# A change to a kernel

A Trainium2 kernel in raw Bass. Each change is traced through the code before it is run; then its result is given, and at the end why.

## The inputs

From the reference program:

~~~python
D_MODEL = 1024
BATCH = 1
SEQ = 256
DEPTH = 2
PLE_DIM = 256
DIFF_HEADS = 8
DIFF_HEAD_DIM = 64
DIFF_V_DIM = 2 * DIFF_HEAD_DIM
MLA_HEADS = 8
MLA_Q_RANK = 384
MLA_KV_RANK = 256
MLA_NOPE_DIM = 64
MLA_ROPE_DIM = 32
MLA_V_DIM = 64
ROPE_THETA = 10000.0
REL_BUCKETS = 32
REL_MAX_DIST = 128
DENSE_FF = 2816
N_EXPERTS = 8
TOP_K = 2
EXPERT_FF = 3584
EXPERT_BLOCK = 128
Q_BLOCK = 128
EPS = 1e-5
DEEPNORM_ALPHA = (2.0 * DEPTH) ** 0.25
DEEPNORM_BETA = (8.0 * DEPTH) ** -0.25
N_DENSE = (DEPTH + 1) // 2
N_MOE = DEPTH // 2
DIFF_Q_COLS = DIFF_HEADS * 2 * DIFF_HEAD_DIM
DIFF_K_COLS = DIFF_HEADS * 2 * DIFF_HEAD_DIM
DIFF_V_COLS = DIFF_HEADS * DIFF_V_DIM
GATE_COLS = 2 * D_MODEL
IN_SIZES = (DIFF_Q_COLS, DIFF_K_COLS, DIFF_V_COLS, MLA_Q_RANK, MLA_KV_RANK, MLA_ROPE_DIM, GATE_COLS)
IN_SPLIT_IDX = [sum(IN_SIZES[:j + 1]) for j in range(len(IN_SIZES) - 1)]
IN_COLS = sum(IN_SIZES)
D_FF = 2816
A_CHUNK = 128
A_GROUPS = 4
A_GROUP_DIM = 128
B_WINDOW = 128
C_HEADS = 4
def setup_inputs(seed=0):
    out = dict(first_inputs(seed))
    for name, value in second_inputs(seed + 1).items():
        if name != "x":
            out[name + "_2"] = value
    return out
def setup_inputs(seed=0):
    import zlib
    import numpy as np
    out = dict(_drawn_inputs(seed))
    spreads = {}
    factors = {'mla_kv_norm_g': 3.198, 'attn_sinks_2': 3.117, 'b_gate': 4.577}
    for name, (base, spread) in spreads.items():
        noise = np.random.default_rng([zlib.crc32(name.encode()), seed]).standard_normal(out[name].shape)
        drawn = base * np.exp(spread * noise) if base else spread * noise
        out[name] = __import__('jax').numpy.asarray(drawn.astype(out[name].dtype))
    for name, factor in factors.items():
        out[name] = (out[name] * factor).astype(out[name].dtype)
    return out
~~~

## The kernel

This version passes the check below. Parts that the changes do not touch are left out, as marked.

~~~python
import math
from contextlib import ExitStack
import numpy as np
import concourse.bass as bass
from concourse import mybir
F32 = mybir.dt.float32
I32 = mybir.dt.int32
U32 = mybir.dt.uint32
ALU = mybir.AluOpType
ACT = mybir.ActivationFunctionType
AX = mybir.AxisListType.X
P = 128
# ... lines 13 to 20 left out
DENSE_FF, EXPERT_FF, EXPERTS = 2816, 3584, 8
# ... lines 22 to 68 left out
CAP = 3 * SEQ * 2 // EXPERTS // 2
SMALL_CAP = 5 * SEQ * 2 // EXPERTS // 4
FULL = 3
MIDDLE = 2
MIDDLE_CAP = 11 * SEQ * 2 // EXPERTS // 8
TIERS = ((0, MIDDLE, CAP), (MIDDLE, FULL, MIDDLE_CAP), (FULL, EXPERTS - 1, SMALL_CAP), (EXPERTS - 1, EXPERTS, SMALL_CAP))
# ... lines 75 to 143 left out
class Signal:
    def __init__(self, sem, per):
        self.sem, self.per = sem, per
    def by(self, layer, n=None):
        return self.sem, layer * self.per + (self.per if n is None else n)
# ... lines 149 to 153 left out
def build(nc, a, out):
    with ExitStack() as ctx:
# ... lines 156 to 340 left out
        def _(sp):
            def load(c, turns, source, words=GEMM):
                if not (isinstance(turns, int) and c + SLOTS * turns < SLOTS):
# ... lines 344 to 471 left out
        def _(pe):
# ... lines 473 to 518 left out
            def network(which, c0, turns, begin=None, finish=None):
                def whole_unit():
# ... lines 521 to 523 left out
                    for h in range(1 if begin is None else HALVES):
                        if begin is not None:
                            begin(h)
                        tokens = slice(0, SEQ) if begin is None else slice(h * P, (h + 1) * P)
                        for i in range(2):
                            if which > DENSE and h == 0 and i == 1:
                                pe.wait_ge(*ffn["taken"].by(which - 1))
                            for m in range(2):
                                if begin is not None and h == 0 and i == m == 1:
# ... lines 533 to 535 left out
                            if h == 1 or begin is None:
# ... lines 537 to 603 left out
                for name in ("P7", "P4"):
                    for p in range(last - 2, last + 1):
                        if name == "P4" and p == last and finish is not None:
# ... lines 607 to 622 left out
            def expert_rounds(e, up, down, ready=None):
                with pe.Fori(0, ROUNDS) as g:
                    for q in range(ROUND + 1):
                        if q < ROUND:
                            pe.wait_ge(expert_loaded[q], 16 * (ROUNDS * e + g + 1))
                            if q == 0 and ready is not None:
# ... lines 629 to 651 left out
            def expert_result(e, following=None):
                for h in range(HALVES):
                    m = pe.transpose(psum[0:CAP, 6 + h, 4 * CAP:4 * CAP + P], slots_hot[:, h, :], ident[:])
                m.then_inc(route["turned"].sem, 1)
                for n, copied in enumerate(("copied_act", "copied_dve")):
                    pe.wait_ge(*route[copied].by(e, 1))
                    for k in range(4):
                        m = pe.transpose(psum[0:CAP, n, k * P:(k + 1) * P], y_columns[:, 4 * n + k, :], ident[:])
                    m.then_inc(route["y_turned"].sem, 1)
                if following is not None:
                    gather(e + 1, following)
                pe.wait_ge(*route["copied_act"].by(e))
                pe.wait_ge(*route["copied_dve"].by(e))
                for h in range(HALVES):
                    for n in range(2):
                        m = pe.matmul(psum[:, 2 + 2 * h + n], tokens_hot[0:CAP, h, :], expert_rows[0:CAP, n * 512:(n + 1) * 512], start=True, stop=True)
                    m.then_inc(route["scattered"].sem, 1)
# ... lines 669 to 684 left out
            def half_rows(jobs, name, lhs, half, first, turns, early, late, within=None, where=1):
                for part, ready in enumerate((early, late)):
                    pe.wait_ge(*ready)
                    for n in range(2):
                        pe.wait_ge(*landed(first + n, turns))
                        if part == 1 and n == where and within is not None:
# ... lines 691 to 704 left out
            for l in range(LAYERS):
# ... lines 706 to 908 left out
                else:
# ... lines 910 to 912 left out
                    with pe.If(most <= CAP):
                        gather(0, CAP)
                        for first, last, tokens in TIERS[:-1]:
                            with pe.Fori(first, last) as e:
                                expert_rounds(e, lambda q: chosen_up(q, tokens), lambda q: chosen_down(q, tokens), route["columns"])
                                expert_result(e, tokens)
                        e, _, tokens = TIERS[-1]
                        expert_rounds(e, lambda q: chosen_up(q, tokens), lambda q: chosen_down(q, tokens), route["columns"])
                        expert_result(e)
# ... lines 922 to 924 left out
            for l in range(LAYERS):
# ... lines 926 to 945 left out
                def begin_network(name, n):
                    def begin(h):
                        if h is None:
# ... lines 949 to 1089 left out
        def _(act):
# ... lines 1091 to 1118 left out
            def expert_result(e):
                act.wait_ge(expert_used, EXPERT_UNITS * (e + 1))
                nc.scalar.copy(y_columns[:, 0:4, :], psum[:, 4, 0:4 * CAP].rearrange("p (k t) -> p k t", k=4)).then_inc(route["copied_act"].sem, 1)
                act.wait_ge(*route["y_turned"].by(e, 1))
                nc.scalar.copy(expert_rows[0:CAP, 0:512], psum[0:CAP, 0]).then_inc(route["copied_act"].sem, 1)
# ... lines 1124 to 1139 left out
            for l in range(LAYERS):
# ... lines 1141 to 1226 left out
                else:
                    act.wait_ge(*once["slotted"].by(0))
                    most = act.value_load(busiest[0:1, 0:1], min_val=0, max_val=SEQ)
                    with act.If(most <= CAP):
                        gathered_columns(0)
                        for first, last, tokens in TIERS[:-1]:
                            with act.Fori(first, last) as e:
                                expert_silus(e, tokens)
                                expert_result(e)
                                gathered_columns(e + 1)
                        e, _, tokens = TIERS[-1]
                        expert_silus(e, tokens)
                        expert_result(e)
# ... lines 1240 to 1329 left out
        def _(dve):
# ... lines 1331 to 1403 left out
                dve.wait_ge(*ffn["gated"].by(which, p + 2))
                if p > 3:
                    dve.wait_ge(*ffn["paired"].by(which, p - 3))
                v.tensor_tensor(t[:, 0], b[:, 0, hi], b[:, 0, lo], ALU.subtract).then_inc(ffn["down_sum"].sem, 1)
                v.tensor_tensor(hs[:, 0], first[:, P:SEQ], second[:, P:SEQ], ALU.add).then_inc(ffn["down_sum"].sem, 1)
                v.tensor_tensor(t[:, 2], b[:, 1, hi], b[:, 0, hi], ALU.subtract).then_inc(ffn["down_sum"].sem, 1)
                v.tensor_tensor(hs[:, 2], first[:, 0:P], first[:, P:SEQ], ALU.subtract).then_inc(ffn["down_sum"].sem, 1)
                dve.wait_ge(*ffn["down_sum"].by(which, done + 2))
                v.tensor_tensor(t[:, 1], b[:, 1, hi], t[:, 0], ALU.subtract).then_inc(ffn["down_sum"].sem, 1)
                v.tensor_tensor(hs[:, 1], hs[:, 0], first[:, 0:P], ALU.subtract).then_inc(ffn["down_sum"].sem, 1)
                dve.wait_ge(*ffn["down_sum"].by(which, done + 6))
                v.tensor_tensor(t[:, 3], t[:, 1], b[:, 1, lo], ALU.subtract).then_inc(ffn["down_sum"].sem, 1)
                v.tensor_tensor(hs[:, 3], second[:, 0:P], hs[:, 1], ALU.subtract).then_inc(ffn["down_sum"].sem, 1)
            def network_tiles(which, c0, turns):
                sum_tokens(which)
                sum_weights(which, c0, turns, 2, range(4))
                for i in range(2):
                    dve.wait_ge(*ffn["silu"].by(which, i + 1))
                    v.tensor_tensor(hidden[:, i, :], silus[0][:, i, :], psum[:, whole_unit_bank(which) + i, SEQ:2 * SEQ], ALU.mult).then_inc(ffn["gated"].sem, 1)
                for u in range(1, FFN_STEPS):
                    fold(which, c0, turns, u)
                    if u + 2 < FFN_STEPS:
                        sum_weights(which, c0, turns, u + 2, range(4))
                    gate_unit(which, u)
                    if u == FFN_STEPS - 2:
                        sum_pair(which, c0, turns, 0)
                        sum_pair(which, c0, turns, 1)
                for p in range(2, FFN_STEPS):
                    sum_pair(which, c0, turns, p)
            def scaled_add(o, x, scale):
                if scale == 1.0:
                    m = v.tensor_tensor(o, x, o, ALU.add)
                else:
                    m = v.scalar_tensor_tensor(out=o, in0=x, scalar=scale, in1=o, op0=ALU.mult, op1=ALU.add)
                m.then_inc(ffn["taken"].sem, 1)
            def add_half(which, h, place, scale, part=None):
                P6, P5, P2, P3, P7, P4 = (psum[:, bank] for bank in (3, 4, 0, 5, 1, 7))
                u2, u4, u3, last, p1 = (result_sum[:, j] for j in range(5))
                low, high = place[:, h, 0:512], place[:, h, 512:]
                if h == 0:
                    dve.wait_ge(*ffn["silu"].by(which))
                    scaled_add(low, p1, scale)
                    dve.wait_ge(*ffn["summed"].by(which, 2))
                    v.tensor_tensor(u2, p1, P6, ALU.add).then_inc(ffn["taken"].sem, 1)
                    dve.wait_ge(*ffn["summed"].by(which, 3))
                    dve.wait_ge(*ffn["taken"].by(which, 2))
                    v.tensor_tensor(u4, u2, P5, ALU.add).then_inc(ffn["taken"].sem, 1)
                    dve.wait_ge(*ffn["summed"].by(which, 4))
                    scaled_add(low, P2, scale)
                    dve.wait_ge(*ffn["summed"].by(which, 5))
                    dve.wait_ge(*ffn["taken"].by(which, 3))
                    v.tensor_tensor(last, u4, P3, ALU.add).then_inc(ffn["taken"].sem, 1)
                    dve.wait_ge(*ffn["taken"].by(which, 5))
                    scaled_add(high, last, scale)
                elif part != 1:
                    dve.wait_ge(*ffn["summed"].by(which, 6))
                    v.tensor_tensor(u3, u2, P7, ALU.add).then_inc(ffn["taken"].sem, 1)
                    dve.wait_ge(*ffn["taken"].by(which, 7))
                    v.tensor_tensor(last, u3, P5, ALU.add).then_inc(ffn["taken"].sem, 1)
                    dve.wait_ge(*ffn["taken"].by(which, 8))
                    scaled_add(high, last, scale)
                if h == 1 and part != 0:
                    dve.wait_ge(*ffn["summed"].by(which, 7))
                    v.tensor_tensor(u4, u3, P4, ALU.subtract).then_inc(ffn["taken"].sem, 1)
                    dve.wait_ge(*ffn["taken"].by(which, 10))
                    scaled_add(low, u4, scale)
            def map_slots(slots):
                slot_number = router[:, KT * EXPERTS + EXPERTS + 2 * P:]
                for h in range(HALVES):
                    v.tensor_scalar(slots_hot[:, h, :], slot_number[:, 0:CAP], slots(h), None, ALU.is_equal).then_inc(route["hot"].sem, 1)
            def clear_accumulators(width, n):
                v.memset(psum[:, 4:4 + n, 0:width], 0.0).then_inc(route["cleared"].sem, 1)
            def expert_tiles(e, tokens, apart):
                with dve.Fori(0, ROUNDS) as g:
                    for q in range(ROUND):
                        dve.wait_ge(*moe["silu"].by(e, ROUND * g + q + 1))
                        v.tensor_tensor(hT[:, q % 4, 0:tokens], sil[:, q % 2, 0:tokens], psum[:, q % 4, apart:apart + tokens], ALU.mult).then_inc(moe["gated"].sem, 1)
                dve.wait_ge(expert_used, EXPERT_UNITS * (e + 1))
            def add_result(e, bank, h):
                for n in range(2):
                    part = R[:, h, 512 * n:512 * n + 512]
                    v.scalar_tensor_tensor(out=part, in0=psum[:, bank + 2 * h + n], scalar=pick_of[:, h, bass.ds(e, 1)],
                                           in1=part, op0=ALU.mult, op1=ALU.add).then_inc(moe["taken"].sem, 1)
            def expert_result(e):
# ... lines 1488 to 1494 stand in the diff
                dve.wait_ge(*route["scattered"].by(e, 1))
                add_result(e, 2, 0)
            def expert_second(e):
                dve.wait_ge(*route["scattered"].by(e, 2))
                add_result(e, 2, 1)
            dve.wait_ge(start_loaded, 16 * START_LOADS)
            v.memset(stat[:, 255:256], 0.0).then_inc(ffn["folded"].sem, FOLDS_AHEAD)
            v.tensor_copy(pos, positions).then_inc(once["setup"].sem, 1)
            v.tensor_tensor(lambdas[:, :, 0, :], lambdas[:, :, 0, :], lambdas[:, :, 1, :], ALU.mult).then_inc(once["setup"].sem, 1)
            dve.wait_ge(once["setup"].sem, 2)
            v.tensor_reduce(lam_work[:, 0:2 * LAYERS], lambdas[:, :, 0, :], AX, ALU.add).then_inc(once["lam_sum"].sem, 1)
            for h in range(HALVES):
                v.tensor_scalar(angle[:, 0, h], inv_freq, pos[:, SEQ + h:SEQ + h + 1], None, ALU.mult).then_inc(once["setup"].sem, 1)
            dve.wait_ge(once["setup"].sem, 4)
            for q in range(2):
                v.tensor_scalar(angle[:, 1 + q], angle[:, 0], 0.5 / math.pi, 0.25 * q, ALU.mult, ALU.add).then_inc(once["setup"].sem, 1)
            dve.wait_ge(once["setup"].sem, 6)
            for sign in (MAGIC, -MAGIC):
                v.tensor_scalar(angle[:, 1:3], angle[:, 1:3], sign, None, ALU.add).then_inc(once["setup"].sem, 1)
                dve.wait_ge(once["setup"].sem, 7 + (sign < 0))
            for part, term in enumerate(TWO_PI):
                for q in range(2):
                    v.scalar_tensor_tensor(out=angle[:, 3 + q], in0=angle[:, 1 + q], scalar=-term,
                                              in1=angle[:, 3 + q] if part else angle[:, 0], op0=ALU.mult, op1=ALU.add).then_inc(once["setup"].sem, 1)
                dve.wait_ge(once["setup"].sem, 10 + 2 * part)
            v.tensor_scalar(angle[:, 4], angle[:, 4], 0.5 * math.pi, None, ALU.add).then_inc(once["setup"].sem, 1)
            dve.wait_ge(once["setup"].sem, 15)
            v.tensor_scalar(angle[:, 3:5], angle[:, 3:5], PI_DOWN, -PI_DOWN, ALU.min, ALU.max).then_inc(once["setup"].sem, 1)
            v.tensor_scalar(past, pos[:, SEQ + HALVES:], block_tables[:, 2 * BLOCK_ROWS * HEADS:], None, ALU.subtract).then_inc(once["ind"].sem, 1)
            v.tensor_tensor(block_delta, block_tables[:, 0:BLOCK_ROWS * HEADS], block_tables[:, BLOCK_ROWS * HEADS:2 * BLOCK_ROWS * HEADS],
                            ALU.subtract).then_inc(once["ind"].sem, 1)
            def reach(r):
                if r < 2:
                    dve.wait_ge(*once["ind"].by(0, 2))
                else:
                    dve.wait_ge(*f["full"].by(0, JOBS1[0][f"bias{r // 2 - 1}"] + 1))
                for n in range(4):
                    for h, (lo, hi) in enumerate(((0, P), (P, MAP))):
                        at = h * GROUPS1 + 4 * r + n
                        v.tensor_scalar(reached[r % 2][:, n, lo:hi], pos[:, 0:hi - lo], past[:, at:at + 1], None, ALU.is_le).then_inc(once["ind"].sem, 1)
            def norm_half(l, n, h):
                dve.wait_ge(*s["rs"].by(l, 2 * n + h + 1))
                v.tensor_scalar(xn[:, h], X[:, h], rs[:, h:h + 1], None, ALU.mult).then_inc(s["n"].sem, 1)
            for l in range(LAYERS):
                J = JOBS1[l]
                def rotate(x1, x2, y1, y2, h, base, rotated):
                    if h:
                        dve.wait_ge(*f[rotated].by(l, 2))
                    for n, (x, t) in enumerate(((x1, 1), (x2, 0), (x1, 0), (x2, 1))):
                        t_ = trig[:, t, h].unsqueeze(1).broadcast_to([P, HEADS, HALF_ROPE])
                        v.tensor_tensor(rope_tmp[:, n], x, t_, ALU.mult).then_inc(f["rope_tmp"].sem, 1)
                    dve.wait_ge(*f["rope_tmp"].by(l, base + 4))
                    return ((y1, rope_tmp[:, 0], rope_tmp[:, 1], ALU.subtract), (y2, rope_tmp[:, 2], rope_tmp[:, 3], ALU.add))
                if l == 0:
                    for r in range(2 * BIAS_JOBS):
                        reach(r)
                    dve.wait_ge(*once["lam_exp"].by(0))
                    powers = lam_work[:, 4:4 + 2 * LAYERS].rearrange("p (l w) -> p l w", w=2)
                    v.tensor_tensor(neg_lambda, powers[:, :, 1], powers[:, :, 0], ALU.subtract).then_inc(once["setup"].sem, 1)
                    dve.wait_ge(once["setup"].sem, 17)
                    for n in range(LAYERS):
                        v.tensor_scalar(neg_lambda[:, n:n + 1], neg_lambda[:, n:n + 1], -LAM_INIT[n], None, ALU.add).then_inc(once["setup"].sem, 1)
                    dve.wait_ge(*once["setup"].by(0))
                dve.wait_ge(*f["latent_rs"].by(l))
                for n, (lo, hi) in enumerate(((0, Q_RANK), (Q_RANK, Q_RANK + KV_RANK))):
                    for h in range(HALVES):
                        v.tensor_scalar(latent[:, h, lo:hi], latent[:, h, lo:hi], rs[:, 2 * n + h:2 * n + h + 1], None, ALU.mult).then_inc(f["latent_n"].sem, 1)
                dve.wait_ge(*once["trig"].by(0))
                for h in range(HALVES):
                    lo = Q_RANK + KV_RANK
                    x1, x2 = (latent[:, h, lo + i:lo + i + HALF_ROPE].unsqueeze(1).broadcast_to([P, HEADS, HALF_ROPE]) for i in (0, HALF_ROPE))
                    y1, y2 = (kcat[:, h, :, NOPE + i:NOPE + i + HALF_ROPE] for i in (0, HALF_ROPE))
                    for y, t0_, t1_, op in rotate(x1, x2, y1, y2, h, 4 * h, "kcat"):
                        v.tensor_tensor(y, t0_, t1_, op).then_inc(f["kcat"].sem, 1)
                if l == 0:
                    dve.wait_ge(*once["bias_moved"].by(0))
                    for h in range(HEADS):
                        v.tensor_tensor(bias[:, h], bias[:, h], causal, ALU.add).then_inc(once["bias"].sem, 1)
                dve.wait_ge(*f["full"].by(l, J["cq_turn"] + 1))
                for k in range(3):
# ... lines 1575 to 1693 left out
                        dve.wait_ge(*ffn["taken"].by(DENSE, 11 if h else 6))
                        norm_front(1, h)
                        norm_back(1, h)
                    dve.wait_ge(*f["x"].by(l))
                else:
                    dve.wait_ge(*f["full"].by(l, J["route"] + 1))
                    v.tensor_copy(logit, pair(J, "route")[:, 0:HALVES * EXPERTS].rearrange("p (h e) -> p h e", h=HALVES)).then_inc(once["tops"].sem, 1)
                    dve.wait_ge(*once["tops"].by(0, 1))
                    for h in range(HALVES):
                        v.max(tops[:, h], logit[:, h]).then_inc(once["tops"].sem, 1)
                    dve.wait_ge(*once["tops"].by(0, 3))
                    for h in range(HALVES):
                        v.max_index(top_idx[:, h * 8:h * 8 + 8], tops[:, h], logit[:, h]).then_inc(once["tops"].sem, 1)
                    v.tensor_tensor(top_gate[:, :, 1:2], tops[:, :, 1:2], tops[:, :, 0:1], ALU.subtract).then_inc(once["tops"].sem, 1)
                    dve.wait_ge(*once["tops"].by(0, 5))
                    dve.wait_ge(*once["top_exp"].by(0))
                    v.tensor_copy(top_gate[:, :, 4:6], top_idx[:].rearrange("p (h e) -> p h e", h=HALVES)[:, :, 0:2]).then_inc(once["pick"].sem, 1)
                    v.tensor_scalar(top_gate[:, :, 1:2], top_gate[:, :, 0:1], 1.0, None, ALU.add).then_inc(once["pick"].sem, 1)
                    dve.wait_ge(*once["pick"].by(0, 2))
                    iota = router[:, KT * EXPERTS:KT * EXPERTS + EXPERTS]
                    for which, o in ((0, mask), (1, mask2)):
                        for h in range(HALVES):
                            v.tensor_scalar(o[:, h], iota, top_gate[:, h, 4 + which:5 + which], None, ALU.is_equal).then_inc(once["masked"].sem, 1)
                    dve.wait_ge(*once["masked"].by(0, 4))
                    v.tensor_tensor(mask, mask, mask2, ALU.add).then_inc(once["masked"].sem, 1)
                    dve.wait_ge(*once["masked"].by(0))
                    v.reciprocal(top_gate[:, :, 2:3], top_gate[:, :, 1:2]).then_inc(once["pick"].sem, 1)
                    dve.wait_ge(*once["pick"].by(0, 3))
                    v.tensor_tensor(top_gate[:, :, 3:4], top_gate[:, :, 0:1], top_gate[:, :, 2:3], ALU.mult).then_inc(once["pick"].sem, 1)
                    dve.wait_ge(*once["pick"].by(0, 4))
                    for h in range(HALVES):
                        for which, o in ((0, pick[:, h]), (1, logit[:, h])):
                            v.tensor_scalar(o, iota, top_gate[:, h, 4 + which:5 + which], top_gate[:, h, 2 + which:3 + which],
                                                   ALU.is_equal, ALU.mult).then_inc(once["pick"].sem, 1)
                    dve.wait_ge(*once["pick"].by(0, 8))
                    v.tensor_tensor(pick, pick, logit, ALU.add).then_inc(once["pick"].sem, 1)
                    dve.wait_ge(*f["full"].by(l, J["rank"] + 1))
                    o = pair(J, "rank")
                    ties, limits = (router[:, at:at + EXPERTS] for at in (KT * EXPERTS + EXPERTS + 3 * P, KT * EXPERTS + 2 * EXPERTS + 3 * P))
                    v.scalar_tensor_tensor(out=by_expert[:, 0:2], in0=o[:, 0:2 * EXPERTS].rearrange("p (h e) -> p h e", h=HALVES),
                                           scalar=1.0, in1=mask, op0=ALU.add, op1=ALU.mult).then_inc(once["slotted"].sem, 1)
                    v.tensor_copy(by_expert[:, 5], o[:, 2 * EXPERTS:3 * EXPERTS]).then_inc(once["slotted"].sem, 1)
                    v.tensor_copy(by_expert[:, 4], iota).then_inc(once["slotted"].sem, 1)
                    v.memset(in_order[:, :, EXPERTS:], 0.0).then_inc(once["slotted"].sem, 1)
                    dve.wait_ge(*once["slotted"].by(0, 2))
                    v.tensor_tensor(keys, by_expert[:, 5], ties, ALU.add).then_inc(once["slotted"].sem, 1)
                    map_slots(lambda h: by_expert[:, h, 0:1])
                    square = [P, EXPERTS, EXPERTS]
                    dve.wait_ge(*once["slotted"].by(0, 5))
                    v.tensor_tensor(greater, keys.unsqueeze(1).broadcast_to(square), keys.unsqueeze(2).broadcast_to(square), ALU.is_gt).then_inc(once["slotted"].sem, 1)
                    dve.wait_ge(*once["slotted"].by(0, 6))
                    v.tensor_reduce(places, greater, AX, ALU.add).then_inc(once["slotted"].sem, 1)
                    dve.wait_ge(*once["slotted"].by(0, 7))
                    v.tensor_tensor(placed, places.unsqueeze(1).broadcast_to(square), iota.unsqueeze(2).broadcast_to(square), ALU.is_equal).then_inc(once["slotted"].sem, 1)
                    dve.wait_ge(*once["slotted"].by(0, 8))
                    dve.wait_ge(*once["pick"].by(0, 9))
                    cube = [P, 6, EXPERTS, EXPERTS]
                    v.tensor_tensor(moved, by_expert.unsqueeze(2).broadcast_to(cube), placed.unsqueeze(1).broadcast_to(cube), ALU.mult).then_inc(once["slotted"].sem, 1)
                    dve.wait_ge(*once["slotted"].by(0, 9))
                    v.tensor_reduce(in_order[:, :, 0:EXPERTS], moved, AX, ALU.add).then_inc(once["slotted"].sem, 1)
                    dve.wait_ge(*once["slotted"].by(0, 10))
                    v.tensor_copy(expert_order[:], in_order[:, 4, 0:EXPERTS]).then_inc(once["slotted"].sem, 1)
                    v.tensor_tensor(keys, in_order[:, 5, 0:EXPERTS], limits, ALU.add).then_inc(once["slotted"].sem, 1)
                    dve.wait_ge(*once["slotted"].by(0, 12))
                    v.tensor_reduce(top_gate[:, 0, 0:1], keys, AX, ALU.max).then_inc(once["pick"].sem, 1)
                    dve.wait_ge(*once["pick"].by(0, 10))
                    v.tensor_copy(busiest[:], top_gate[:, 0, 0:1]).then_inc(once["slotted"].sem, 1)
                    for h in range(HALVES):
                        embed(h)
                    dve.wait_ge(*f["embedded"].by(l))
                    dve.wait_ge(*once["slotted"].by(0))
                    most = dve.value_load(busiest[0:1, 0:1], min_val=0, max_val=SEQ)
                    with dve.If(most <= CAP):
                        for first, last, tokens in TIERS[:-1]:
                            with dve.Fori(first, last) as e:
                                clear_accumulators(4 * CAP, 2)
                                expert_tiles(e, tokens, CAP)
                                expert_result(e)
                                expert_second(e)
                                dve.wait_ge(*moe["taken"].by(e))
                        e, _, tokens = TIERS[-1]
                        clear_accumulators(4 * CAP, 2)
                        expert_tiles(e, tokens, CAP)
                        expert_result(e)
                        dve.wait_ge(*moe["taken"].by(e, 2))
                        norm_front(1, 0)
                        norm_back(1, 0)
                        expert_second(e)
                    with dve.Else():
                        clear_accumulators(512, 4)
                        with dve.Fori(0, EXPERTS) as e:
                            expert_tiles(e, SEQ, SEQ)
                            for h in range(HALVES):
                                add_result(e, 4, h)
                            dve.wait_ge(*moe["taken"].by(e))
                            clear_accumulators(512, 4)
                        norm_front(1, 0)
                        norm_back(1, 0)
                    norm_half(0, 0, 0)
                    dve.wait_ge(*moe["taken"].by(EXPERTS - 1))
                    norm_stats(1, 1)
                    first_turn_in(0)
                    norm_scale(1, 1)
                    norm_back(1, 1)
                    sum_weights(1, BLOCK2, 0, 1, (0,))
                    norm_half(0, 0, 1)
                    sum_weights(1, BLOCK2, 0, 1, (1,))
                    first_turn_in(1)
                    sum_weights(1, BLOCK2, 0, 1, (2, 3))
            for l in range(LAYERS):
                J = JOBS2
                turns = l * (LAYER2 // SLOTS)
                def column(name, k, l=l):
                    at = l * N_COLS2 + COLS2[name] + k
                    return cols2[:, at:at + 1]
                def turn_in(name, h, l=l):
                    dve.wait_ge(*s["full"].by(l, J[f"{name}_turn{h}"] + 1))
                    for k in range(4 - 4 * h, KT - 4 * h):
                        v.tensor_scalar(xT[:, k, h * P:(h + 1) * P], pair(J, f"{name}_turn{h}")[:, k * P:(k + 1) * P], column(name, k, l), None,
                                        ALU.mult).then_inc(s["turned_dve"].sem, 1)
                dve.wait_ge(*s["turned_act"].by(l, 8))
                dve.wait_ge(*s["turned_dve"].by(l, 8))
                network_tiles(2 * l + 1, BLOCK2, turns)
                add_half(2 * l + 1, 0, X, 0.5)
                norm_half(l, 1, 0)
                add_half(2 * l + 1, 1, X, 0.5, 0)
                turn_in("mix", 0)
                add_half(2 * l + 1, 1, X, 0.5, 1)
                norm_half(l, 1, 1)
                turn_in("mix", 1)
                dve.wait_ge(*once["tables_loaded"].by(0))
                sinks = neg_sinks[:, l * 2 * HEADS:(l + 1) * 2 * HEADS]
                v.tensor_scalar(sinks, sinks, -1.0, None, ALU.mult).then_inc(once["sinks"].sem, 1)
                dve.wait_ge(*s["av_rs"].by(l))
                for h in range(HALVES):
                    v.tensor_scalar(v2[:, h], v2[:, h], rs[:, 4 + h:5 + h], None, ALU.mult).then_inc(s["av_n"].sem, 1)
                dve.wait_ge(*s["full"].by(l, J["b_kv"] + 1))
                for n in range(2):
                    here = slice(64 * n, 64 * n + 64)
                    v.tensor_copy(bkT[here, n, :], banks(J, "b_kv")[here, 0, 0:SEQ]).then_inc(s["bkv"].sem, 1)
                v.tensor_copy(bv, banks(J, "b_kv")[:, 1, 0:SEQ].rearrange("p (h c) -> p h c", h=2)).then_inc(s["bkv"].sem, 1)
                dve.wait_ge(*s["cq"].by(l))
                v.tensor_tensor(c_qw, c_qT[:, :, P:SEQ], q_decay, ALU.mult).then_inc(s["cqw"].sem, 1)
                dve.wait_ge(*s["full"].by(l, J["a_mix"] + 1))
                for g in range(A_GROUPS):
                    v.scalar_tensor_tensor(out=yaT[:, g].rearrange("p (h t) -> p h t", h=2),
                                                  in0=pair(J, "a_mix")[:, g * SEQ:(g + 1) * SEQ].rearrange("p (h t) -> p h t", h=2),
                                                  scalar=column("v_norm", g), in1=bs[:, g:g + 1, :].broadcast_to([P, 2, P]),
                                                  op0=ALU.mult, op1=ALU.add).then_inc(s["ya_tmp"].sem, 1)
                dve.wait_ge(*s["ya_tmp"].by(l))
                dve.wait_ge(*s["uT"].by(l))
                v.tensor_tensor(yaT, yaT, uT, ALU.mult).then_inc(s["yaT"].sem, 1)
                dve.wait_ge(*s["full"].by(l, J["c_krow"] + 1))
                v.tensor_tensor(c_kw, pair(J, "c_krow")[:, 0:512].rearrange("p (h d) -> p h d", h=C_HEADS),
                                       k_decay.unsqueeze(2).broadcast_to([P, C_HEADS, P]), ALU.mult).then_inc(s["ckw"].sem, 1)
                dve.wait_ge(once["sinks"].sem, l + 1)
                def maxima(i):
                    score_max(s, l, i, i % 2, J, lambda o, x, m: v.scalar_tensor_tensor(
                        out=o, in0=swa_dist, scalar=-(2.0 ** -(2 * i + m + 1)) * SWA_DIM ** 0.5, in1=x, op0=ALU.mult, op1=ALU.add))
                    at = l * 2 * HEADS + 4 * i
                    negs = neg_sinks[:, at:at + 4].rearrange("p (m b) -> p m b", m=2)
                    v.scalar_tensor_tensor(out=attv[:, i, NEGM], in0=attv[:, i, MAXS], scalar=-SWA_DIM ** -0.5, in1=negs,
                                           op0=ALU.mult, op1=ALU.min).then_inc(s["negated"].sem, 1)
                    dve.wait_ge(*s["negated"].by(l, i + 1))
                    v.tensor_tensor(attv[:, i, SINK], attv[:, i, NEGM], negs, ALU.subtract).then_inc(s["sink_diff"].sem, 1)
                def weigh(i):
                    dve.wait_ge(*s["exped"].by(l, 4 * i + 4))
# ... lines 1861 to 1953 left out
    before = np.where(q + P - k < P, q + P - k, -NEG)
# ... lines 1955 to 1994 left out
def arrange(i):
# ... lines 1996 to 2009 left out
    a = dict(
# ... lines 2011 to 2018 left out
        router=np.concatenate([tiles(i["router_w"][0]), repeated(np.arange(EXPERTS, dtype=np.float32)),
# ... lines 2020 to 2022 left out
                               repeated(np.repeat([float(CAP - tokens) for _, _, tokens in TIERS], [last - first for first, last, _ in TIERS]).astype(np.float32))], axis=1),
# ... lines 2024 to 2060 left out
~~~

## The check

Each version is built for the chip and then run in the instruction-level simulator with its race detector on. The run must end, and the outputs must be finite and agree with the reference within bounds. A version can fail by a data race, a semaphore race, a deadlock, NaN or inf, wrong values, a read of memory that it has not written, or a refusal by the build. The simulator fills memory that was never written with NaN and refuses most reads of bytes that still belong to an earlier tile.

## Change 1, to the kernel above

~~~diff
--- before.py
+++ after.py
@@ -1488,7 +1488,7 @@
                 v.tensor_copy(y_columns[:, 4:8, :], psum[:, 5, 0:4 * CAP].rearrange("p (k t) -> p k t", k=4)).then_inc(route["copied_dve"].sem, 1)
                 dve.wait_ge(*route["turned"].by(e))
                 v.tensor_copy(tokens_hot[0:CAP], psum[0:CAP, 6:8, 4 * CAP:4 * CAP + P]).then_inc(route["copied_dve"].sem, 1)
-                if e is not TIERS[-1][0]:
+                if not isinstance(e, int):
                     map_slots(lambda h: slot_of[:, h, bass.ds(e + 1, 1)])
                 dve.wait_ge(*route["y_turned"].by(e))
                 v.tensor_copy(expert_rows[0:CAP, 512:], psum[0:CAP, 1]).then_inc(route["copied_dve"].sem, 1)
~~~

### Trace

1. One hunk, in the VectorE `expert_result(e)`. The guard on `map_slots(lambda h: slot_of[:, h, bass.ds(e + 1, 1)])` changes from `e is not TIERS[-1][0]` to `not isinstance(e, int)`. The guarded call writes `slots_hot[:, h, :]`, reads `slot_of` at column `e + 1` and the `slot_number` slice of `router`, and increments `route["hot"]` once per half. No shape, bank or buffer size is edited.

2. The constants. The inputs give `SEQ = 256` and the kernel has `EXPERTS = 8`. `CAP = 3*256*2 // 8 // 2 = 96`. `SMALL_CAP = 5*256*2 // 8 // 4 = 80`. `MIDDLE_CAP = 11*256*2 // 8 // 8 = 88`. So `TIERS = ((0, 2, 96), (2, 3, 88), (3, 7, 80), (7, 8, 80))` and `TIERS[-1][0]` is the Python int 7.

3. The call sites of the VectorE `expert_result`. There are two, both under `with dve.If(most <= CAP):`.
 - Looped site: `for first, last, tokens in TIERS[:-1]: with dve.Fori(first, last) as e: ... expert_result(e)`. The Python loop traces three bodies, for the ranges (0, 2), (2, 3) and (3, 7).
 - Last site: `e, _, tokens = TIERS[-1]` followed by `expert_result(e)`.
 The `dve.Else()` branch does not call `expert_result`, so the hunk does not reach it.

4. The last site, expert 7. `e` is unpacked from `TIERS[-1]`, so it is the very object `TIERS[-1][0]`. Old guard: `e is not TIERS[-1][0]` is False, call skipped. New guard: `isinstance(7, int)` is True, so `not` gives False, call skipped. Could column `e + 1 = 8` of `slot_of` now be read? The call that would read it is not traced, so that closes at `e, _, tokens = TIERS[-1]`.

5. The looped site. Both guards are Python tests made once per traced body, not once per trip. The old guard is True when `e` is not the int object 7. The new guard is True when `e` is not an int. They differ only if `Fori` hands the body a plain int other than 7. The `with` statement enters its body once, so for (0, 2) one `e` has to stand for experts 0 and 1, and for (3, 7) one `e` has to stand for 3, 4, 5 and 6. A single Python int cannot take several values, so `e` is a run-time loop value there. That fits `scalar=pick_of[:, h, bass.ds(e, 1)]` in `add_result`, a dynamic slice. Both guards are True in these two bodies.

6. The one-trip range (2, 3). Could `Fori(2, 3)` yield the constant 2, which the new guard would skip? Then `slots_hot` would keep expert 2's slots while the TensorE lines `pe.transpose(psum[0:CAP, 6 + h, ...], slots_hot[:, h, :], ident[:])` and `gather(e + 1, following)` run for expert 3, and `route["hot"]` would fall two increments short. The Trainium skill does not say what `Fori` yields for one trip. The printed code opens this range with the same `with dve.Fori(first, last) as e:` line as the other two, and no printed line turns `e` into an int. On the printed lines the guard is True for this body as well.

7. The `route["hot"]` count, run by hand with two halves. `map_slots(lambda h: by_expert[:, h, 0:1])` gives 2 increments for expert 0's slots. Trip e = 0 maps column 1, total 4. Trip e = 1 maps column 2, total 6. Trip e = 2 maps column 3, total 8. Trips e = 3 to 6 map columns 4 to 7, totals 10, 12, 14, 16. Expert 7 adds none. That is 8 experts times 2, under both guards. The waits on `route["hot"]` sit in lines left out; the increments they count arrive in unchanged number and place.

8. The rewrite of `slots_hot` against its TensorE reader. `dve.wait_ge(*route["turned"].by(e))` stands before `map_slots`, and the increment `m.then_inc(route["turned"].sem, 1)` is attached to the second transpose. The Trainium skill, "TensorE: Matmul & The Clock Gate", states that matmuls end in program order and that a transpose is a matmul, so that increment covers both halves' reads. The body of `gather` is left out. No instruction is added, removed or moved next to this wait.

9. Weighing. At the last site and the two multi-trip bodies the two guards give the same value by the printed lines, so the traced VectorE stream is the same as in the passing version. The riskiest access is the `slot_of[:, h, bass.ds(e + 1, 1)]` read and `slots_hot` write in the one-trip body for expert 2, which stays in place because `e` comes from `with dve.Fori(first, last) as e:`. A constant there would show as a deadlock on `route["hot"]`, but no printed line produces one. The version is forecast to pass.

Verdict before the run: it passes the check (chance of passing: 90 in 100).

### Result

The version deadlocked.

~~~text
DeadlockException: Deadlock detected!
simulate(): machine quiescent with 51 timeline(s) still parked — deadlock:
  core 0 I-10624: parked on SemWait { wait: SyncWait { sync_type: semaphore, id: 239, ant_name: Some("route_gathered"), wait_mode: sem_ge_imm, wait_value: Some(4), wait_reg: None }, receive_overhead_ns: 8 }
  core 0 I-12811: parked on SemWait { wait: SyncWait { sync_type: semaphore, id: 244, ant_name: Some("route_scattered"), wait_mode: sem_ge_imm, wait_value: Some(5), wait_reg: None }, receive_overhead_ns: 7 }
  core 0 I-1330: parked on SemWait { wait: SyncWait { sync_type: semaphore, id: 166, ant_name: Some("first_ln_aggr"), wait_mode: sem_ge_imm, wait_value: Some(7), wait_reg: None }, receive_overhead_ns: 35 }
[cut]
~~~

## Trying a fix

Step 6 named the fault: the range `(2, 3)` yields an int, so expert 2 skips `map_slots`. The cut message agrees: `route_scattered` 5 is expert 2's `by(e, 1)`, 2 * 2 + 1; `route_gathered` 4 is likely expert 3's gather. The repair must exclude only the last expert.

~~~diff
--- before.py
+++ after.py
@@ -1489,5 +1489,5 @@
                 dve.wait_ge(*route["turned"].by(e))
                 v.tensor_copy(tokens_hot[0:CAP], psum[0:CAP, 6:8, 4 * CAP:4 * CAP + P]).then_inc(route["copied_dve"].sem, 1)
-                if not isinstance(e, int):
+                if not isinstance(e, int) or e + 1 < EXPERTS:
                     map_slots(lambda h: slot_of[:, h, bass.ds(e + 1, 1)])
                 dve.wait_ge(*route["y_turned"].by(e))
~~~

Run-time loop values still take the first term. The int 2 now satisfies 3 < 8 and maps column 3, while the int 7 gives 8 < 8, false, and reads no column 8. `route["hot"]` returns to 16 increments, as in the passing version. The comparison is never made on a run-time value, because the first term decides there. The remaining risk is a constant of another type, which the printed lines make unlikely. Chance of passing: 96 in 100.

The patched version passed the check.

The pass confirms that `e` is an int in the one-trip body: for a run-time `e` the added term would change nothing. The patch cures the fault, since expert 2 maps the next slots again, and gives up only the purely type-based guard. The waits on `route["hot"]` and the reading of `route_gathered` as expert 3's gather rest on left-out lines, and the run does not settle which of these waits stops first. The patched version was not run on a chip.

## Why change 1 failed

The deciding rule comes from the runs: a one-trip `Fori`, here `Fori(2, 3)`, hands its body a plain Python int, so a type test cannot tell that body from the last site. The original guard kept the call because 2 is not 7.

A chip would hang too (not run): the increments are missing from the program, and the Trainium skill, "Debugging Trainium Hangs", names unsatisfiable semaphore waits as a cause of hangs.

The trace in hindsight. Step 6 asked the right question, "Could `Fori(2, 3)` yield the constant 2", and followed it to the missing increments. It then closed on "no printed line turns `e` into an int", assuming that a one-trip `Fori` yields a run-time value. Step 5's argument, that one int cannot take several values, does not cover one trip, so nothing supported that.

The printed code does not prove what `Fori` yields. It does show `MIDDLE = 2` and `FULL = 3`, the only body where the two guards can differ, so the whole verdict hung on this open point and 90 was far too high.

Step 7 is false from "Trip e = 2 maps column 3, total 8": the count stays at 6, and the counts differ between the guards. Step 8's "No instruction is added, removed or moved" is false: two `tensor_scalar` writes of `slots_hot` vanish. Step 9's "same as in the passing version" and its claim that the one-trip call "stays in place" fall with them, as does step 6's "the guard is True for this body as well".

To carry over. When a guard changes from testing a loop index's value to testing its type, such as `isinstance(e, int)`, list every `Fori` range that reaches it and treat a one-trip range as yielding a plain int, as (2, 3) did here. Then recount the semaphore increments that the guarded call supplies.
